# A change to a kernel

A Trainium2 kernel in Tile. Each change is traced through the code before it is run; then its result is given, and at the end why.

## The inputs

From the reference program:

~~~python
D_MODEL = 1024
BATCH = 1
SEQ = 1024
DEPTH = 1
ML_HEADS = 4
ML_DIM = 64
ML_WIDTH = ML_HEADS * ML_DIM
ML_CHUNK = 64
CONV_W = 4
DA_HEADS = 4
DA_QK_DIM = 32
DA_V_DIM = 2 * DA_QK_DIM
DA_WIDTH = DA_HEADS * DA_V_DIM
NSA_HEADS = 8
NSA_GROUPS = 2
NSA_REP = NSA_HEADS // NSA_GROUPS
NSA_DIM = 64
NSA_WIDTH = NSA_HEADS * NSA_DIM
NSA_KV = NSA_GROUPS * NSA_DIM
CMP_BLOCK = 32
CMP_STRIDE = 16
CMP_HIDDEN = 4 * NSA_DIM
SEL_BLOCK = 64
SEL_TOPK = 16
WINDOW = 512
Q_BLOCK = 128
D_MIX = ML_WIDTH + DA_WIDTH + NSA_WIDTH
D_FF = 4 * D_MODEL
EPS = 1e-6
FORCE_SCORE = 1e4
IN_SIZES = (ML_WIDTH, ML_WIDTH, ML_WIDTH, ML_WIDTH, ML_HEADS, ML_HEADS,
            2 * DA_HEADS * DA_QK_DIM, 2 * DA_HEADS * DA_QK_DIM, DA_WIDTH,
            NSA_WIDTH, NSA_KV, NSA_KV, NSA_KV, NSA_KV, NSA_KV, NSA_KV, 3 * NSA_HEADS)
IN_COLS = sum(IN_SIZES)
kernel_name = 'hybrid_mlstm_diffattn_nsa_block'
F32 = jnp.float32
_drawn_inputs = setup_inputs
def setup_inputs(seed: int = 0) -> dict:
    key = jax.random.key(seed)
    ks = jax.random.split(key, 18)
    def nrm(k, shape, scale):
        return jax.random.normal(k, shape, F32) * scale
    x = nrm(ks[0], (BATCH, SEQ, D_MODEL), 1.0)
    norm1 = 1.0 + nrm(ks[1], (DEPTH, D_MODEL), 0.02)
    w_in = nrm(ks[2], (DEPTH, D_MODEL, IN_COLS), D_MODEL ** -0.5)
    ml_conv = nrm(ks[3], (DEPTH, CONV_W, 2 * ML_WIDTH), CONV_W ** -0.5)
    ig_bias = nrm(ks[4], (DEPTH, ML_HEADS), 0.1)
    fg_bias = jnp.linspace(3.0, 6.0, ML_HEADS, dtype=F32)[None, :] + nrm(ks[5], (DEPTH, ML_HEADS), 0.01)
    ml_gate_bias = jnp.concatenate([ig_bias, fg_bias], axis=-1)
    ml_norm = 1.0 + nrm(ks[6], (DEPTH, ML_WIDTH), 0.02)
    da_lambda = nrm(ks[7], (DEPTH, 4, DA_QK_DIM), 0.1)
    da_norm = 1.0 + nrm(ks[8], (DEPTH, DA_WIDTH), 0.02)
    nsa_pe = nrm(ks[9], (DEPTH, 2, CMP_BLOCK, NSA_DIM), 0.1)
    nsa_w1 = nrm(ks[10], (DEPTH, 2, CMP_BLOCK * NSA_DIM, CMP_HIDDEN), (CMP_BLOCK * NSA_DIM) ** -0.5)
    nsa_w2 = nrm(ks[11], (DEPTH, 2, CMP_HIDDEN, NSA_DIM), CMP_HIDDEN ** -0.5)
    w_out = nrm(ks[12], (DEPTH, D_MIX, D_MODEL), D_MIX ** -0.5)
    norm2 = 1.0 + nrm(ks[13], (DEPTH, D_MODEL), 0.02)
    w_ff1 = nrm(ks[14], (DEPTH, D_MODEL, D_FF), D_MODEL ** -0.5)
    w_ff2 = nrm(ks[15], (DEPTH, D_FF, D_MODEL), D_FF ** -0.5)
    final_norm = 1.0 + nrm(ks[16], (D_MODEL,), 0.02)
    return {'x': x, 'norm1': norm1, 'w_in': w_in, 'ml_conv': ml_conv, 'ml_gate_bias': ml_gate_bias,
            'ml_norm': ml_norm, 'da_lambda': da_lambda, 'da_norm': da_norm, 'nsa_pe': nsa_pe,
            'nsa_w1': nsa_w1, 'nsa_w2': nsa_w2, 'w_out': w_out, 'norm2': norm2,
            'w_ff1': w_ff1, 'w_ff2': w_ff2, 'final_norm': final_norm}
def setup_inputs(seed=0):
    import zlib
    import numpy as np
    out = dict(_drawn_inputs(seed))
    spreads = {}
    factors = {'ml_norm': 83.631,
     'da_norm': 110.864,
     'nsa_pe': 38.638,
     'norm2': 12.252,
     'final_norm': 23.56,
     'nsa_w1': 3.465,
     'nsa_w2': 2.956}
    for name, (base, spread) in spreads.items():
        noise = np.random.default_rng([zlib.crc32(name.encode()), seed]).standard_normal(out[name].shape)
        drawn = base * np.exp(spread * noise) if base else spread * noise
        out[name] = jnp.asarray(drawn.astype(out[name].dtype))
    for name, factor in factors.items():
        out[name] = (out[name] * factor).astype(out[name].dtype)
    return out
~~~

## The kernel

This version passes the check below. Parts that the changes do not touch are left out, as marked.

~~~python
import math
from contextlib import ExitStack
import concourse.bass as bass
import concourse.tile as tile
from concourse import mybir
from concourse._compat import with_exitstack
F32 = mybir.dt.float32
F32R = mybir.dt.float32r
BF16 = mybir.dt.bfloat16
AF = mybir.ActivationFunctionType
ALU = mybir.AluOpType
AX = mybir.AxisListType
PSUM = bass.MemoryType.PSUM
P = 128
S = 1024
D = 1024
NT = S // P
KT = D // P
# ... lines 19 to 21 left out
LAM_INIT = 0.8 - 0.6 * math.exp(-0.3 * 0)
C_MLQ, C_MLK, C_MLV, C_MLO, C_MLI = 0, 256, 512, 768, 1024
C_DAQ, C_DAK, C_DAV = 1032, 1288, 1544
C_NSQ, C_KC, C_VC, C_KS, C_VS, C_KW, C_VW, C_NSG = 1800, 2312, 2440, 2568, 2696, 2824, 2952, 3080
# ... lines 26 to 49 left out
):
# ... lines 51 to 53 left out
    w_in_r = w_in[0].rearrange("(kt p) c -> p kt c", p=P)
    w_out_r = w_out[0].rearrange("(kt p) c -> p kt c", p=P)
    w1_r = w_ff1[0].rearrange("(kt p) c -> p kt c", p=P)
    w2_r = w_ff2[0].rearrange("(kt p) c -> p kt c", p=P)
    def rows_bc(src, n, off=0):
# ... lines 59 to 68 stand in the diff
    def unit(name, shape=(P, 1024), dt=F32):
        v = up.tile([P, UW], dt, tag="u", name=name)[:, 0:math.prod(shape[1:])]
        return v.rearrange("p (a b) -> p a b", a=shape[1]) if len(shape) == 3 else v
    groups = {}
    turns = {}
    def bank(name, shape=(P, 512), tag="d"):
# ... lines 75 to 77 left out
        return mm.tile(list(shape), F32, tag=f"p{i}", name=name, bufs=1)
# ... lines 79 to 82 left out
    def merge(*streams):
        done = [0.0] * len(streams)
        pos = [0] * len(streams)
        total = [sum(c for c, _ in st) / w for st, w in streams]
        while True:
            live = [i for i, (st, _) in enumerate(streams) if pos[i] < len(st)]
            if not live:
                return
            i = min(live, key=lambda z: done[z] / max(total[z], 1e-9))
            c, fn = streams[i][0][pos[i]]
            pos[i] += 1
            done[i] += c
            fn()
    def merged(*streams):
        res = []
        def rec(c, fn):
            return c, (lambda: res.append((c, fn)))
        merge(*[([rec(c, fn) for c, fn in st], w) for st, w in streams])
        return res
    def small(name, n, dt=F32, p=P, bufs=None):
        return sm.tile([p, n], dt, tag=name, name=name, bufs=bufs)
    def hi_lo(src, hi, lo, scale=1.0):
        nc.scalar.activation(hi, src, AF.Copy, scale=scale)
# ... lines 106 to 109 left out
    ident = const.tile([P, P], F32, name="ident")
# ... lines 111 to 117 left out
    def rstd_of(name, ss, n, width):
        v = small(name + "_v", n)
        nc.vector.tensor_scalar(v, ss, 1.0 / width, EPS, op0=ALU.mult, op1=ALU.add)
        r = small(name + "_r", n)
        nc.gpsimd.tensor_tensor(r, v, mhalf[:, :n], op=ALU.pow)
        return r
    def norm_pre(name, xt, g_bc, t):
        junk = unit(f"{name}_j{t}")
        ss = small("n_ss", 1)
# ... lines 127 to 130 left out
    def norm_post(name, xs, dst_hi, dst_lo, t):
        h, tt = t // 4, t % 4
        for z in range(2):
            pt = bank(f"{name}_pt{t}_{z}", (P, 4, P))
            for k in range(4):
                kt = 4 * z + k
                nc.tensor.transpose(pt[:, k, :], xs[:, kt * P:(kt + 1) * P], ident)
            for u in range(2):
                hi = dst_hi[h][2 * z + u][:, :, tt * P:(tt + 1) * P]
                lo = dst_lo[h][2 * z + u][:, :, tt * P:(tt + 1) * P]
# ... lines 141 to 152 left out
    nc.sync.dma_start(g1, rows_bc(norm1, D))
    def T_mov(tiles, kt, h):
        return tiles[h][kt // 2][:, kt % 2, :]
    def T_stat(tiles, kt, t):
        tt = t % 4
        return tiles[t // 4][kt // 2][:, kt % 2, tt * P:(tt + 1) * P]
    NA = 264
    o_sb = [unit(f"o{i}", (P, 4, 256)) for i in range(2)]
# ... lines 161 to 173 stand in the diff
        def load():
            st["raw"] = [unit(f"{name}_raw{q}", (P, 4, NA)) for q in range(2)]
            for q in range(2):
                o = 0
                for c0, c in cols:
                    nc.sync.dma_start(st["raw"][q][:, :, o:o + c], w_in_r[:, 4 * q:4 * q + 4, c0:c0 + c])
                    o += c
        def split():
            st["w"] = [], []
            for q in range(2):
                wh = unit(f"{name}_hi{q}", (P, 4, NA), F32R)
                wl = unit(f"{name}_lo{q}", (P, 4, NA), F32R)
                hi_lo(st["raw"][q][:, :, 0:n], wh[:, :, 0:n], wl[:, :, 0:n])
                if g0 is not None:
                    hi_lo(wg[:, 4 * q:4 * q + 4, g0:g0 + 8], wh[:, :, n:n + 8], wl[:, :, n:n + 8])
                st["w"][0].append(wh)
                st["w"][1].append(wl)
        def tok(t):
            wh, wl = st["w"]
            pt = bank(f"{name}_p{t}")
            i = 0
            for kt in range(KT):
                for a, b in ((hTh, wh), (hTl, wh), (hTh, wl)):
                    nc.tensor.matmul(pt[:, :NA], T_stat(a, kt, t), b[kt // 4][:, kt % 4, :], start=(i == 0), stop=(i == 23))
                    i += 1
            evac(t, pt)
        return [(0.1, load), (0.1, split)] + [(2.7, lambda t=t: tok(t)) for t in range(NT)]
# ... lines 201 to 206 left out
    def evC(t, pt):
# ... lines 208 to 211 left out
    def evD(t, pt):
# ... lines 213 to 224 left out
    pB = proj_tok("pB", [(C_MLV, 256)], 0, evB)
# ... lines 226 to 229 left out
    for t in range(NT):
# ... lines 231 to 234 left out
        if t + 2 < NT:
            xs.append(norm_pre("n1", xts[t + 2], g1, t + 2))
        if t == 5:
            pB[0][1]()
        if t == 7:
            pB[1][1]()
        pA[2 + t]()
# ... lines 242 to 252 stand in the diff
            wh, wl = st["w"]
            pt = bank(f"{name}_p{h}")
            i = 0
            for kt in range(KT):
                for a, b in ((wh, hTh), (wl, hTh), (wh, hTl)):
                    nc.tensor.matmul(pt, a[:, kt, :], T_mov(b, kt, h), start=(i == 0), stop=(i == 23))
                    i += 1
            evac(h, pt)
        return [(0.1, load), (0.1, split), (5.2, lambda: half(0)), (5.2, lambda: half(1))]
    def run(tasks):
        for _, fn in tasks:
            fn()
    def ahead(groups, done=0):
        res = []
        for i, g in enumerate(groups):
            if i == 0:
                res += g[done:2]
                if len(groups) > 1:
                    res.append(groups[1][0])
            body = list(g[2:])
            nxt = []
            if i + 1 < len(groups):
                nxt.append((max(1, len(body) // 2) - 1, groups[i + 1][1]))
            if i + 2 < len(groups):
                nxt.append((max(1, len(body) // 2) - 1, groups[i + 2][0]))
            for z, tsk in enumerate(body):
                res += [f for at, f in nxt if at == z]
                res.append(tsk)
        return res
    cw = const.tile([P, 4, 4], F32, name="cw")
    with nc.allow_non_contiguous_dma("conv weights"):
        for j in range(4):
# ... lines 285 to 292 stand in the diff
            cv = unit(f"mlqk{j}")
            nc.vector.tensor_scalar(cv, zp, cw[:, j, 3:4], None, op0=ALU.mult)
            for d in range(1, 4):
                nc.vector.scalar_tensor_tensor(cv[:, d:S], zp[:, 0:S - d], cw[:, j, 3 - d:4 - d], cv[:, d:S],
                                               op0=ALU.mult, op1=ALU.add)
# ... lines 298 to 315 stand in the diff
                            pattern=[[1, P]], channel_multiplier=-1)
    NR = NT * 4
    identr = mlp.tile([NR, NR], F32R, name="identr", bufs=1)
    nc.vector.tensor_copy(identr, ident[0:NR, 0:NR])
    par = mlp.tile([NR, 2, 64], F32, name="par", bufs=1)
    nc.vector.tensor_reduce(par[:, :, 0:1], ident[0:NR, 0:NR].rearrange("p (n a) -> p a n", a=2), axis=AX.X, op=ALU.add)
    nc.vector.tensor_copy(par[:, :, 1:64], par[:, :, 0:1].to_broadcast([NR, 2, 63]))
    msk = mlp.tile([NR, 2 * NT], F32, name="msk", bufs=1)
    nc.vector.tensor_reduce(msk, ident[0:NR, 0:NR].rearrange("p (n a) -> p n a", a=2), axis=AX.X, op=ALU.add)
    def mrow(name, n=P, p=NR, dt=F32):
        return mlp.tile([p, n], dt, name=name, bufs=1)
# ... lines 327 to 369 left out
        p1 = bank("mlp1", tag="pre")
# ... lines 371 to 377 left out
    def pre_weights():
        p2 = bank("mlp2", tag="pre")
# ... lines 380 to 385 left out
        nc.vector.tensor_tensor(bT, bT, cmf, op=ALU.add)
        nc.scalar.activation(bT, bT, AF.Exp, scale=-1.0)
    def pre_cols():
        pcol = bank("mlcol", tag="pre")
        for i, rows in enumerate((er, uT, bT)):
            nc.tensor.transpose(pcol[:, i * NR:(i + 1) * NR], rows, ident[0:NR, 0:NR])
        nc.vector.tensor_copy(cols.rearrange("p a c h -> p (a c h)"), pcol[:, 0:3 * NR])
        nc.vector.tensor_scalar(cols[:, 1], cols[:, 1], 0.125, None, op0=ALU.mult)
# ... lines 394 to 401 stand in the diff
    def ml_a(c):
        ck = slice(c * P, (c + 1) * P)
        pa = [bank(f"mla{c}_{a}", (P, 4, P), "ma") for a in range(2)]
        for h in range(4):
            nc.tensor.matmul(pa[h % 2][:, 2 + h // 2, :], identr[:, 4 * c + h:4 * c + h + 1].to_broadcast([NR, P]), cm,
# ... lines 407 to 428 left out
    def ml_b(c):
# ... lines 430 to 463 left out
        den = small("mlden", 4)
        nc.vector.scalar_tensor_tensor(den, num[:, :, 64], -1.0, num[:, :, 64], op0=ALU.mult, op1=ALU.max)
        nc.vector.tensor_tensor(den, den, cols[:, 2, c, :], op=ALU.max)
        nc.vector.reciprocal(den, den)
        y = mlp.tile([P, 256], F32, tag="y", name=f"mly{c}", bufs=2)
        nc.vector.tensor_tensor(y.rearrange("p (h d) -> p h d", h=4), num[:, :, 0:64],
# ... lines 470 to 477 stand in the diff
            ml_tasks.append((2.0, lambda c=c: ml_a(c + 1)))
        ml_tasks.append((2.2, lambda c=c: ml_b(c)))
    def proj_staged(nm, c0, dst, scale):
        d = {}
        def ev(h, pt):
            if h == 0:
                d["h"], d["l"] = unit(nm + "_sh", dt=F32R), unit(nm + "_sl", dt=F32R)
            hs = slice(512 * h, 512 * h + 512)
            hi_lo(pt, d["h"][:, hs], d["l"][:, hs], scale)
            if h == 1:
                nc.sync.dma_start(dst(0), f32(d["h"]))
                nc.sync.dma_start(dst(1), f32(d["l"]))
        return proj_T(nm, c0, ev)
    KH, KL = {}, {}
    def proj_keys(br, c0):
        bi = "sw".index(br)
        def ev(h, pt):
            if h == 0:
# ... lines 496 to 502 stand in the diff
                o = slice(64 - 64 * g, 128 - 64 * g)
                nc.scalar.copy(KH[br, g][r, hs], pt[r, :])
                nc.scalar.copy(KH[br, g][o, hs], pt[r, :])
                nc.vector.tensor_tensor(KL[br, g][0:64, hs], pt[r, :], f32(KH[br, g][r, hs]), op=ALU.subtract)
        return proj_T("k" + br, c0, ev)
    raws = {}
    def proj_cmp(nm, c0):
        def ev(h, pt):
            if h == 0:
                raws[nm] = [unit(f"{nm}T{g}") for g in range(2)]
            for g in range(2):
                dst = raws[nm][g]
                r = slice(64 * g, 64 * g + 64)
                eng = nc.scalar.copy if g == 0 else nc.vector.tensor_copy
                eng(dst[0:64, 512 * h:512 * h + 512], pt[r, :])
                if h == 0:
                    eng(dst[64:128, 0:511], pt[r, 1:512])
                else:
# ... lines 521 to 527 stand in the diff
    vcs = const.tile([P, 2, 2, 64], F32, name="vcs")
    def cmp_setup():
        nc.sync.dma_start(w2c, nsa_w2[0].rearrange("v (k p) d -> p v k d", p=P))
        pe_raw = unit("pe_raw")[0:32, 0:P]
        nc.sync.dma_start(pe_raw, nsa_pe[0].rearrange("v (a b) d -> (v a) (b d)", b=2))
        pe_ps = bank("pe_ps", tag="pre")
        nc.tensor.transpose(pe_ps[:, 0:32], pe_raw, ident[0:32, 0:32])
        nc.vector.tensor_copy(pe2.rearrange("p a b -> p (a b)"), pe_ps[:, 0:32])
        nc.gpsimd.memset(vcs, 0.0)
    def compress(v, nm):
        st = {}
        w1v = nsa_w1[0, v].rearrange("(a p) f -> p a f", p=P)
        def part(a4):
            if a4 == 0:
                st["pb"] = bank(f"cmp{nm}", tag="pre")
                st["w"] = []
                for i in range(2):
                    st["w"].append(unit(f"w1{nm}{i}", (P, 4, 256)))
                    nc.sync.dma_start(st["w"][i], w1v[:, 4 * i:4 * i + 4, :])
            elif a4 < 3:
                st["w"].append(unit(f"w1{nm}{a4 + 1}", (P, 4, 256)))
                nc.sync.dma_start(st["w"][a4 + 1], w1v[:, 4 * a4 + 4:4 * a4 + 8, :])
# ... lines 550 to 556 stand in the diff
                    nc.vector.tensor_scalar(blk[:, g * NCB:(g + 1) * NCB], src[:, o:o + NCB, (2 * a) % 16],
                                            pe2[:, v, a:a + 1], None, op0=ALU.add)
                nc.tensor.matmul(pb[0:2 * NCB, 0:256], blk, w1t[:, aa, :], start=(a == 0), stop=(a == 15))
        def fin():
            pb = st["pb"]
            gl_ = unit(f"gelu{nm}")
            hid, hb, g_t = (gl_[0:2 * NCB, 256 * i:256 * i + 256] for i in range(3))
            nc.scalar.copy(hb, pb[0:2 * NCB, 0:256])
# ... lines 565 to 576 left out
            po = bank(f"cmpo{nm}", tag="pre")
# ... lines 578 to 589 left out
            else:
                for g in range(2):
                    for m in range(2):
                        nc.tensor.matmul(po[0:NCB, g * 64:(g + 1) * 64],
                                         hid[:, m * 2 * NCB + g * NCB:m * 2 * NCB + (g + 1) * NCB],
                                         w2c[:, 1, m, :], start=(m == 0), stop=(m == 1))
                for r in range(2):
                    nc.vector.tensor_scalar(vcs[64 * r:64 * r + NCB, r].rearrange("p g d -> p (g d)"),
# ... lines 598 to 617 stand in the diff
    mlstk.close()
    mdiag = const.tile([P, P], BF16, name="mdiag")
    nc.gpsimd.memset(mdiag, 0.0)
    nc.gpsimd.affine_select(out=mdiag, in_=mdiag, compare_op=ALU.is_ge, fill=NEG, base=0,
                            pattern=[[-1, P]], channel_multiplier=1)
    mtail = const.tile([P, P], BF16, name="mtail")
    nc.gpsimd.memset(mtail, 0.0)
    nc.gpsimd.affine_select(out=mtail, in_=mtail, compare_op=ALU.is_gt, fill=NEG, base=0,
                            pattern=[[1, P]], channel_multiplier=-1)
    mcmp = const.tile([P, NT, 64], BF16, name="mcmp")
    nc.gpsimd.memset(mcmp, 0.0)
    nc.gpsimd.affine_select(out=mcmp, in_=mcmp, compare_op=ALU.is_ge, fill=NEG, base=-31,
# ... lines 630 to 645 stand in the diff
        lam_s = small("lam_s", 2, bufs=1)
        nc.vector.tensor_reduce(lam_s, lp, axis=AX.X, op=ALU.add)
        nc.scalar.activation(lam_s, lam_s, AF.Exp)
        nc.vector.tensor_tensor(nlam, lam_s[:, 1:2], lam_s[:, 0:1], op=ALU.subtract)
        nc.vector.tensor_scalar(nlam, nlam, -LAM_INIT, None, op0=ALU.add)
    dk = {}
    def da_keys(j):
        for jj in range(4):
            K = unit(f"dK{j}{jj}", dt=F32R)
            for b in range(2):
                src = da_d[1, j, b, 32 * jj:32 * jj + 32, :]
                nc.sync.dma_start(f32(K[64 * b:64 * b + 64]), bass.AP(tensor=src.tensor, offset=src.offset,
# ... lines 658 to 664 stand in the diff
                                                                 ap=[[S, 32], [32 * S, 4], [1, P]]))
        st["Q"] = Q
    def da_score(j, qt, hh, st):
        kl = P * (qt + 1)
        if hh == 0:
            st["rden"] = small("da_rden", 2, bufs=4)
            st["att"] = []
        dens = small("da_den", 4, bufs=4)
        ps_ = []
        for m in range(2):
            mp_ = 4 * j + 2 * hh + m
            Q, K = st["Q"][:, 2 * hh + m, :], dk[mp_]
            nm = small("da_nm", 2, bufs=8)
            s_ = []
            for z, n0 in enumerate(range(0, kl, 512)):
                n1 = min(n0 + 512, kl)
                b = bank(f"das{mp_}_{qt}_{z}", tag="ds")
                nc.tensor.matmul(b[:, 0:n1 - n0], Q, K[:, n0:n1], start=True, stop=(n1 < kl))
                if n1 == kl:
                    nc.tensor.matmul(b[:, n1 - n0 - P:n1 - n0], identb, mdiag, start=False, stop=True)
                nc.vector.tensor_reduce(nm[:, z:z + 1], b[:, 0:n1 - n0], axis=AX.X, op=ALU.max, negate=True)
# ... lines 686 to 692 stand in the diff
            ps_.append(p_)
        if kl > 512:
            nc.vector.tensor_tensor(dens[:, 0:2], dens[:, 0:2], dens[:, 2:4], op=ALU.add)
        rden = st["rden"]
        nc.vector.reciprocal(rden[:, hh:hh + 1], dens[:, 0:1])
        cf = small("da_cf", 1, bufs=4)
        nc.vector.reciprocal(cf, dens[:, 1:2])
        nc.vector.scalar_tensor_tensor(cf, cf, dens[:, 0:1], nlam, op0=ALU.mult, op1=ALU.mult)
        nc.vector.scalar_tensor_tensor(ps_[0][:, :kl], ps_[1][:, :kl], cf[:, 0:1], ps_[0][:, :kl],
                                       op0=ALU.mult, op1=ALU.add)
        st["att"].append(ps_[0])
    def da_pv(j, qt, k0, st):
        n = min(4, qt + 1 - k0)
        if k0 == 0:
            st["po"] = bank(f"dao{j}_{qt}", tag="po")
        aT = []
        for hh in range(2):
# ... lines 710 to 716 stand in the diff
            kt = k0 + k
            for hh in range(2):
                h = 2 * j + hh
                nc.tensor.matmul(st["po"][64 * hh:64 * hh + 64, 0:P], dav[kt // 4][:, kt % 4, h * 64:(h + 1) * 64],
# ... lines 721 to 738 stand in the diff
        prev = None
        for qt in range(NT):
            st = sts[qt]
            sc_t = [(0.12 * (qt + 1) + 0.2, lambda qt=qt, hh=hh, st=st: da_score(j, qt, hh, st)) for hh in range(2)]
            if qt + 1 < NT:
                sc_t.insert(0, (0.1, lambda qt=qt: da_query(j, qt + 1, sts[qt + 1])))
            tasks += sc_t if prev is None else merged((sc_t, 1.0), (prev, 1.0))
            prev = [(0.44 * min(4, qt + 1 - k0), lambda qt=qt, k0=k0, st=st: da_pv(j, qt, k0, st))
                    for k0 in range(0, qt + 1, 4)] + [(0.1, lambda qt=qt, st=st: da_fin(j, qt, st))]
        return tasks + prev
    set_banks(d=(0, 1), ds=(2, 3, 4, 5), dt=(6,), po=(7,))
# ... lines 750 to 759 stand in the diff
            src = nq_d[z, 0, :, qt * P:(qt + 1) * P]
            nc.sync.dma_start(f32(dst), bass.AP(tensor=src.tensor, offset=src.offset,
                                                ap=[[S, 64], [64 * S, 8], [1, P]]))
        st["QS"], st["M2"] = QS, M2
        st["nm"] = small("ns_nm", 16, bufs=3)
        st["nm2"] = small("ns_nm2", 16, bufs=3)
        st["cf"] = small("ns_cf", 24, bufs=4)
    def ns_cmp(qt):
        st = ns_st[qt]
# ... lines 769 to 773 left out
            nc.tensor.matmul(o, st["QS"][:, h, :], kcs_h[:, g, :], start=True, stop=False)
            nc.tensor.matmul(o, st["QS"][:, h, :], kcs_l[:, g, :], start=False, stop=False)
            nc.tensor.matmul(o, identb, mcmp[:, qt, :], start=False, stop=True)
# ... lines 777 to 783 stand in the diff
                                 accum_out=dn[:, h:h + 1])
        nc.vector.tensor_scalar(dn, dn, 1e-30, None, op0=ALU.max)
        nc.vector.reciprocal(dn, dn)
        nc.vector.tensor_tensor(dn, dn, gt[:, :, 0], op=ALU.mult)
        nc.vector.tensor_tensor(pc, pc, dn[:, :, None].to_broadcast([P, 8, 64]), op=ALU.mult)
# ... lines 789 to 795 stand in the diff
            nc.tensor.matmul(py[:, h * 64:(h + 1) * 64], pcT[:, h // 2, :], vcs[:, h % 2, h // 4, :],
                             start=True, stop=True)
        nc.scalar.copy(st["y"], py)
    def ns_range(br, qt):
        k0 = 0 if br == "s" else max(0, qt - 4)
        return k0, qt + 1 - k0
    def ns_max(qt):
        st = ns_st[qt]
        tasks = []
        for bi, br in enumerate(("s", "w")):
            k0, nk = ns_range(br, qt)
            kl = nk * P
            for pi, off in enumerate(range(0, kl, 512)):
                w = min(512, kl - off)
                nb = 512 // w
                def piece(h0, bi=bi, br=br, pi=pi, off=off, w=w, nb=nb, k0=k0, kl=kl):
# ... lines 812 to 823 left out
                    dst = (st["nm"] if pi == 0 else st["nm2"])[:, 8 * bi + h0:8 * bi + h0 + n]
                    nc.vector.tensor_reduce(dst, mx_[:, 0:n * w].rearrange("p (h k) -> p h k", h=n), axis=AX.X,
                                            op=ALU.max, negate=True)
                    if pi == 1 and h0 + n >= 8:
                        a = st["nm"][:, 8 * bi:8 * bi + 8]
                        nc.vector.tensor_tensor(a, a, st["nm2"][:, 8 * bi:8 * bi + 8], op=ALU.min)
                for h0 in range(0, 8, nb):
                    tasks.append((0.42 * w * min(nb, 8) / 1000.0 + 0.05, lambda h0=h0, f=piece: f(h0)))
# ... lines 832 to 838 stand in the diff
        tasks.append((0.15, rows))
        return [(0.05, lambda: ns_q(qt))] + tasks + [(3.5, lambda: ns_cmp(qt))]
    def ns_attn(qt):
        st = ns_st[qt]
        units = [(bi, br, k) for bi, br in enumerate(("s", "w")) for k in range(ns_range(br, qt)[1])]
        tasks = []
# ... lines 845 to 851 stand in the diff
                nc.tensor.matmul(s_, KL[br, g][0:66, ks], st["M2"][0:66, gs, :], start=True, stop=False)
                nc.tensor.matmul(s_, KH[br, g][:, ks], st["QS"][:, gs, :], start=False, stop=True)
                nc.scalar.activation(pT[:, g, :], s_, AF.Exp)
            pv = pT.rearrange("p g (r q) -> p (g r) q", r=4)
            if k == nk - 1:
                nc.gpsimd.affine_select(out=pv, in_=pv, compare_op=ALU.is_ge, fill=0.0, base=0,
# ... lines 858 to 862 left out
        def pv_(bi, br, k):
            k0, nk = ns_range(br, qt)
            kt = k0 + k
            pT = st["p", br, k]
            if k == 0:
                st["o", br] = bank(f"nso{br}{qt}", tag="ot")
            for g in (1, 0):
                c0 = P * bi + 64 * g
# ... lines 871 to 888 stand in the diff
            tasks.append((0.9, lambda u=u: score(*u)))
            if i > 0:
                tasks.append((0.9, lambda u=units[i - 1]: pv_(*u)))
        tasks.append((0.9, lambda u=units[-1]: pv_(*u)))
        return tasks
    def ns_fin(qt):
        st = ns_st[qt]
# ... lines 896 to 903 stand in the diff
            nc.tensor.transpose(pt[:, r, :], dsb[:, r, :], ident)
        cf = st["cf"][:, 0:16].rearrange("p (b g r) -> p b g r", b=2, g=2)
        nc.vector.reciprocal(cf, pt.rearrange("p r (b g z) -> p b g r z", b=2, g=2)[:, :, :, :, 0])
        for bi in range(2):
            nc.vector.tensor_tensor(cf[:, bi], cf[:, bi], gt[:, :, :, 1 + bi], op=ALU.mult)
        y = st["y"]
        for bi, br in enumerate(("s", "w")):
# ... lines 911 to 942 stand in the diff
            po = bank(f"wo{part}_{t}_{n}", tag="d")
            i = 0
            for k in range(4):
                for a, b in ((0, 0), (4, 0), (0, 1)):
                    nc.tensor.matmul(po, m_[:, a + k, :], wo[4 * part + k][b][:, ns_], start=(i == 0), stop=(i == 11))
                    i += 1
            nc.vector.tensor_tensor(x2[t][:, ns_], x2[t][:, ns_], po, op=ALU.add)
    def wo_tasks(part, ts):
# ... lines 951 to 954 left out
    set_banks(st=(0, 1), ot=(2,), ch=(3,), mx=(4,), ds=(5, 6), dt=(5, 6), po=(7,))
# ... lines 956 to 963 left out
    for qt in range(NT):
# ... lines 965 to 972 left out
    set_banks(st=(0, 1), ot=(2,), ch=(3,), mx=(4, 5), d=(6, 7))
    later = [sum((fills[q] for q in range(DQ + 1)), [])] + [fills[q] for q in range(DQ + 1, NT)]
    for qt in range(DQ, NT):
# ... lines 976 to 982 left out
    nc.sync.dma_start(g2, rows_bc(norm2, D))
    for t in range(NT):
        xs = norm_pre("n2", x2[t], g2, t)
        if t % 4 == 0:
            for q in range(4):
# ... lines 988 to 994 stand in the diff
    def ff_load(c):
        fs = slice(c * FC, (c + 1) * FC)
        r1 = [unit(f"f1r{c}_{i}", (P, 4, FC)) for i in range(2)]
        res = []
        for i in range(2):
            nc.sync.dma_start(r1[i], w1_r[:, 4 * i:4 * i + 4, fs])
            a = ffp.tile([P, 4, FC], F32R, tag="w1", name=f"f1h{c}_{i}", bufs=6)
            b = ffp.tile([P, 4, FC], F32R, tag="w1", name=f"f1l{c}_{i}", bufs=6)
            hi_lo(r1[i], a, b)
            res.append((a, b))
        return res
    def ff_load2(c):
        res = []
        for i in range(2):
            r2 = unit(f"f2r{c}_{i}")
            nc.sync.dma_start(r2, w2_r[:, 2 * c + i, :])
            a = unit(f"f2h{c}_{i}", dt=F32R)
            b = unit(f"f2l{c}_{i}", dt=F32R)
            hi_lo(r2, a, b)
            res.append((a, b))
        return res
    def ff1(c, w):
        res = []
        for m in range(2):
            ah = unit(f"ah{c}_{m}", dt=F32R)
            al = unit(f"al{c}_{m}", dt=F32R)
            for h in range(2):
                pt = bank(f"ff1_{c}_{m}_{h}")
                i = 0
                for kt in range(KT):
                    wh, wl = (w[kt // 4][z][:, kt % 4, m * P:(m + 1) * P] for z in range(2))
# ... lines 1026 to 1029 left out
                r_ = ffp.tile([P, 512], F32, tag="fr", name=f"fr{c}{m}{h}", bufs=3)
# ... lines 1031 to 1062 left out
    for t in range(NT):
        junk = unit(f"fj{t}")
        ss = small("n_ss", 1)
# ... lines 1066 to 1072 left out
def kernel(**inputs):
# ... lines 1074 to 1080 left out
    for name in _INS:
        a = _np.ascontiguousarray(inputs[name])
        arrays[f"in_{name}_dram"] = a
        args.append(nc.dram_tensor(f"in_{name}_dram", a.shape, _mybir.dt.from_np(a.dtype), kind="ExternalInput").ap())
    for i, (shape, dtype) in enumerate(_OUTS):
        dt = _mybir.dt.from_np(_np.dtype(dtype))
        args.append(nc.dram_tensor(f"out_{i}_dram", shape, dt, kind="ExternalOutput").ap())
# ... lines 1088 to 1091 left out
~~~

## The check

Each version is built for the chip and then run in the instruction-level simulator with its race detector on. The run must end, and the outputs must be finite and agree with the reference within bounds. A version can fail by a data race, a semaphore race, a deadlock, NaN or inf, wrong values, a read of memory that it has not written, or a refusal by the build. The simulator fills memory that was never written with NaN and refuses most reads of bytes that still belong to an earlier tile. Tile gives a tile its slot at its first write; tiles of one tag take their slots in the order in which the code first writes them, while other ready work may be reordered; a deadlock over slots is found when the kernel is built. The race detector takes semaphore waits and drains, with what follows from them, as order. Queue order serves between TensorE's matmuls and transposes, except in the row-tile case below; on another engine it does not order a compute instruction's write after an earlier compute instruction's read, whatever the distance. It also counts as data races, when nothing orders them, two engines on one PSUM bank and 32-partition quadrant, reads included; two matmuls from different row tiles of one tiling mode into one bank and quadrant; and two Pool instructions in which different Q7 cores both read or both write the same 16 partitions, the cores being counted from each operand's start partition. A wait on an engine's compute instruction covers its earlier compute instructions. Most reads of SBUF or PSUM bytes last written under another tensor's name are refused, padding included.

## Change 1, to the kernel above

~~~diff
--- before.py
+++ after.py
@@ -59,10 +59,10 @@
         return bass.AP(tensor=src.tensor, offset=src.offset + off, ap=[[0, P], [1, n]])
     const = ctx.enter_context(tc.tile_pool(name="const", bufs=1))
     sm = ctx.enter_context(tc.tile_pool(name="sm", bufs=3))
-    up = ctx.enter_context(tc.tile_pool(name="up", bufs=37))
+    up = ctx.enter_context(tc.tile_pool(name="up", bufs=32))
     mm = ctx.enter_context(tc.tile_pool(name="mm", bufs=6, space=PSUM))
     dr = ctx.enter_context(tc.tile_pool(name="dr", bufs=1, space=bass.MemoryType.DRAM))
-    ymd_d = dr.tile([S, 512], F32, name="ymd_d")
+    mix_d = dr.tile([2, S, 512], F32, name="mix_d")
     da_d = dr.tile([2, 2, 2, P, S], F32, name="da_d")
     nq_d = dr.tile([2, 4, P, S], F32, name="nq_d")
     UW = 1056
@@ -161,13 +161,15 @@
     dav, vsw = [], []
     gif = const.tile([P, NT, 8], F32, name="gif")
     gns = const.tile([P, NT, 24], F32, name="gns")
+    wstk = ExitStack()
+    wT = wstk.enter_context(tc.tile_pool(name="wT", bufs=2))
     mlstk = ExitStack()
     mlp = mlstk.enter_context(tc.tile_pool(name="mlp", bufs=2, side="right"))
     vaug = mlp.tile([P, NT, 4, 65], F32, name="vaug", bufs=1)
     nc.gpsimd.memset(vaug[:, :, :, 64:65], 1.0)
     gb = const.tile([P, 8], F32, name="gb")
     nc.sync.dma_start(gb, rows_bc(ml_gate_bias, 8))
-    wg = const.tile([P, KT, 24], F32, name="wg")
+    wg = mlp.tile([P, KT, 24], F32, name="wg", bufs=1)
     def proj_tok(name, cols, g0, evac):
         st = {}
         n = sum(c for _, c in cols)
@@ -242,11 +244,11 @@
     def proj_T(name, c0, evac):
         st = {}
         def load():
-            st["raw"] = unit(f"{name}_raw", (P, KT, P))
+            st["raw"] = wT.tile([P, KT, P], F32, tag="raw", name=f"{name}_raw", bufs=2)
             nc.sync.dma_start(st["raw"], w_in_r[:, :, c0:c0 + P])
         def split():
-            wh = unit(f"{name}_hi", (P, KT, P), F32R)
-            wl = unit(f"{name}_lo", (P, KT, P), F32R)
+            wh = wT.tile([P, KT, P], F32R, tag="hi", name=f"{name}_hi", bufs=2)
+            wl = wT.tile([P, KT, P], F32R, tag="lo", name=f"{name}_lo", bufs=2)
             hi_lo(st["raw"], wh, wl)
             st["w"] = wh, wl
         def half(h):
@@ -285,8 +287,11 @@
             nc.sync.dma_start(cw[:, j, :], ml_conv[0].rearrange("w (j p) -> p j w", p=P)[:, j, :])
     mlqk = []
     def ml_conv_silu(j):
-        zp = unit(f"zp{j}")
+        z_ = []
         def ev(h, pt):
+            if h == 0:
+                z_.append(unit(f"zp{j}"))
+            zp = z_[0]
             nc.scalar.copy(zp[:, 512 * h:512 * h + 512], pt)
             if h == 0:
                 return
@@ -298,18 +303,16 @@
             nc.scalar.activation(cv, cv, AF.Silu)
             mlqk.append(cv)
         return proj_T(f"pml{j}", C_MLQ + P * j, ev)
-    gmix = const.tile([P, 512], F32, name="gmix")
-    nc.sync.dma_start(gmix[:, 0:256], rows_bc(ml_norm, 256))
-    nc.sync.dma_start(gmix[:, 256:512], rows_bc(da_norm, 256))
-    nc.vector.tensor_scalar(gmix[:, 256:512], gmix[:, 256:512], 1.0 - LAM_INIT, None, op0=ALU.mult)
-    def head_norm(name, sq, y, dst, goff):
+    gml = mlp.tile([P, 256], F32, name="gml", bufs=1)
+    nc.sync.dma_start(gml, rows_bc(ml_norm, 256))
+    def head_norm(name, sq, y, dst, gain, n):
         nc.vector.tensor_tensor(sq, y, y, op=ALU.mult)
-        ss = small(name + "_hs", 4)
-        nc.vector.tensor_reduce(ss, sq.rearrange("p (h d) -> p h d", h=4), axis=AX.X, op=ALU.add)
-        r = rstd_of("h", ss, 4, 64)
-        y3 = y.rearrange("p (h d) -> p h d", h=4)
-        nc.vector.tensor_tensor(y3, y3, r[:, :, None].to_broadcast([P, 4, 64]), op=ALU.mult)
-        nc.gpsimd.tensor_tensor(dst, y, gmix[:, goff:goff + 256], op=ALU.mult)
+        ss = small(name + "_hs", n)
+        nc.vector.tensor_reduce(ss, sq.rearrange("p (h d) -> p h d", h=n), axis=AX.X, op=ALU.add)
+        r = rstd_of(name, ss, n, 64)
+        y3 = y.rearrange("p (h d) -> p h d", h=n)
+        nc.vector.tensor_tensor(y3, y3, r[:, :, None].to_broadcast([P, n, 64]), op=ALU.mult)
+        nc.gpsimd.tensor_tensor(dst, y, gain, op=ALU.mult)
     tri = mlp.tile([P, P], F32, name="tri", bufs=1)
     nc.gpsimd.memset(tri, 1.0)
     nc.gpsimd.affine_select(out=tri, in_=tri, compare_op=ALU.is_ge, fill=0.0, base=0,
@@ -394,8 +397,10 @@
         nc.vector.tensor_scalar(msk, msk, er[:, P - 1:P], None, op0=ALU.mult)
         nc.tensor.matmul(pcol[:, 128:128 + 2 * NT], par.rearrange("p a m -> p (a m)"), msk, start=True, stop=True)
         nc.vector.tensor_copy(slast.rearrange("p c j -> p (c j)"), pcol[:, 128:128 + 2 * NT])
+    pC = proj_tok("pC", [(C_DAV, 256)], 8, evC)
+    pD = proj_tok("pD", [(C_VS, P), (C_VW, P)], 16, evD)
     pre = [(1.0, f) for f in (pre_gates, pre_cumsum, pre_rows, pre_stab, pre_weights, pre_cols)]
-    merge((ahead([pB] + [ml_conv_silu(j) for j in range(4)], done=2), 1.0), (pre, 1.0))
+    merge((ahead([pB, pC, pD] + [ml_conv_silu(j) for j in range(4)], done=2), 1.0), (pre, 2.0))
     mlq, mlk = mlqk[:2], mlqk[2:]
     cst = [None]
     ml_st = {}
@@ -470,8 +475,8 @@
                                 den[:, :, None].to_broadcast([P, 4, 64]), op=ALU.mult)
         nc.vector.tensor_tensor(y, y, o_sb[c // 4][:, c % 4, :], op=ALU.mult)
         yv = o_sb[c // 4][:, c % 4, :]
-        head_norm("ml", mlp.tile([P, 256], F32, tag="sq", name=f"mlsq{c}", bufs=1), y, yv, 0)
-        nc.sync.dma_start(ymd_d[c * P:(c + 1) * P, 0:256], yv)
+        head_norm("ml", mlp.tile([P, 256], F32, tag="sq", name=f"mlsq{c}", bufs=1), y, yv, gml, 4)
+        nc.sync.dma_start(mix_d[0, c * P:(c + 1) * P, 0:256], yv)
     ml_tasks = [(2.0, lambda: ml_a(0))]
     for c in range(NT):
         if c + 1 < NT:
@@ -496,7 +501,7 @@
                 for g in range(2):
                     KH[br, g] = unit(f"KH{br}{g}", dt=F32R)
                     KL[br, g] = unit(f"KL{br}{g}", dt=F32R)
-                    nc.gpsimd.tensor_copy(KL[br, g][64:96, :], ident[64:96, 64 + bi:65 + bi].to_broadcast([32, S]))
+                    nc.vector.tensor_copy(KL[br, g][64:96, :], ident[64:96, 64 + bi:65 + bi].to_broadcast([32, S]))
             hs = slice(512 * h, 512 * h + 512)
             for g in range(2):
                 r = slice(64 * g, 64 * g + 64)
@@ -521,7 +526,7 @@
                     eng(dst[64:128, 511:1023], pt[r, :])
         return proj_T(nm, c0, ev)
     NCB = 63
-    w2c = const.tile([P, 2, 2, 64], F32, name="w2c")
+    w2c = mlp.tile([P, 2, 2, 64], F32, name="w2c", bufs=1)
     pe2 = const.tile([P, 2, 16], F32, name="pe2")
     kcs_h = const.tile([P, 2, 64], F32R, name="kcs_h")
     kcs_l = const.tile([P, 2, 64], F32R, name="kcs_l")
@@ -550,7 +555,7 @@
             pb, w1t = st["pb"], st["w"][a4]
             for aa in range(4):
                 a = 4 * a4 + aa
-                blk = small("blk", 2 * NCB)
+                blk = mlp.tile([P, 2 * NCB], F32, tag="blk", name=f"blk{nm}{a}", bufs=3)
                 for g in range(2):
                     src = raws[nm][g].rearrange("p (c s) -> p c s", s=16)
                     o = (2 * a) // 16
@@ -598,20 +603,18 @@
                                             po[0:NCB, 0:P], 0.5, None, op0=ALU.mult)
         return [(1.8, lambda a4=a4: part(a4)) for a4 in range(4)] + [(0.5, fin)]
     cmp_setup()
-    pC = proj_tok("pC", [(C_DAV, 256)], 8, evC)
-    pD = proj_tok("pD", [(C_VS, P), (C_VW, P)], 16, evD)
     das = {(n, j): proj_staged(f"da{n}{j}", c0 + P * j, lambda z, n=n, j=j: da_d["qk".index(n), j, z],
                                32.0 ** -0.5 if n == "q" else 1.0) for j in range(2) for n, c0 in (("q", C_DAQ), ("k", C_DAK))}
     nqs = [proj_staged(f"nq{j}", C_NSQ + P * j, lambda z, j=j: nq_d[z, j], 0.125) for j in range(4)]
     kds = [proj_keys("s", C_KS), proj_keys("w", C_KW)]
     gk, gv = proj_cmp("kc", C_KC), proj_cmp("vc", C_VC)
-    fill = [gk, pC, gv, pD, das["q", 0], das["k", 0], das["q", 1], das["k", 1]]
+    fill = [gk, gv, das["q", 0], das["k", 0], das["q", 1], das["k", 1]]
     tk = ahead(fill + nqs + kds)
-    cut_k, cut_v = tk.index(gk[-1]) + 1, tk.index(gv[-1]) + 1
-    cut_d, cut_e = tk.index(pD[-1]) + 1, tk.index(das["k", 1][-1]) + 1
+    cut_k, cut_v, cut_d = (tk.index(g[-1]) + 1 for g in (gk, das["q", 0], das["k", 1]))
     tx = tk[:cut_k] + merged((tk[cut_k:cut_v], 1.0), (compress(0, "kc"), 1.0))
-    tx += merged((tk[cut_v:cut_d], 1.0), (compress(1, "vc"), 1.0)) + tk[cut_d:cut_e]
-    tq = tk[cut_e:]
+    cut_e = tk.index(das["q", 1][-1]) + 1
+    tx += merged((tk[cut_v:cut_e], 1.0), (compress(1, "vc"), 1.0)) + tk[cut_e:cut_d]
+    tq = tk[cut_d:]
     set_banks(d=(0, 1), ma=(2, 3), mn=(4, 5), mk=(6,), pre=(7,))
     run(tx[:5])
     merge((tx[5:], 1.0), (ml_tasks, 1.1))
@@ -630,16 +633,18 @@
                             pattern=[[P, NT], [-16, 64]], channel_multiplier=1)
     ones32 = const.tile([P, 32], F32, name="ones32")
     nc.vector.memset(ones32, 1.0)
-    wstk = ExitStack()
-    wk = wstk.enter_context(tc.tile_pool(name="wk", bufs=2, side="right"))
-    def half(name, shape, dt=F32):
-        return wk.tile(shape, dt, tag="h", name=name, bufs=9)
-    yda = []
+    dstk = ExitStack()
+    wkd = dstk.enter_context(tc.tile_pool(name="wkd", bufs=2, side="right"))
+    gda = wkd.tile([P, 256], F32, name="gda", bufs=1)
+    nc.sync.dma_start(gda, rows_bc(da_norm, 256))
+    nc.vector.tensor_scalar(gda, gda, 1.0 - LAM_INIT, None, op0=ALU.mult)
+    def dtile(name, shape, tag, dt=F32):
+        return wkd.tile(shape, dt, tag=tag, name=name, bufs={"big": 5, "hd": 3, "dq": 2}[tag])
     nlam = const.tile([P, 1], F32, name="nlam")
     def da_lam():
-        lam_in = half("lam_in", [P, P], F32)
+        lam_in = dtile("lam_in", [P, P], "hd")
         nc.sync.dma_start(lam_in, rows_bc(da_lambda, P))
-        lam_p = half("lam_p", [P, P], F32)
+        lam_p = dtile("lam_p", [P, P], "hd")
         l4 = lam_in.rearrange("p (a d) -> p a d", a=4)
         lp = lam_p[:, 0:64].rearrange("p (a d) -> p a d", a=2)
         nc.vector.tensor_tensor(lp, l4[:, 0:4:2, :], l4[:, 1:4:2, :], op=ALU.mult)
@@ -658,7 +663,7 @@
                                                                      ap=[[0, 2], [S, 32], [1, S]]))
             dk[4 * j + jj] = K
     def da_query(j, qt, st):
-        Q = half(f"dQ{j}_{qt}", [P, 4, P], F32R)
+        Q = dtile(f"dQ{j}_{qt}", [P, 4, P], "dq", F32R)
         for i in range(4):
             src = da_d[0, j, i % 2, :, qt * P:(qt + 1) * P]
             nc.sync.dma_start(f32(Q[32 * i:32 * i + 32]), bass.AP(tensor=src.tensor, offset=src.offset,
@@ -686,7 +691,7 @@
                 s_.append((b, n0, n1))
             if len(s_) == 2:
                 nc.vector.tensor_tensor(nm[:, 0:1], nm[:, 0:1], nm[:, 1:2], op=ALU.min)
-            p_ = wk.tile([P, S], F32, tag="big", name=f"dap{mp_}_{qt}", bufs=5) if j == 0 else unit(f"dap{mp_}_{qt}")
+            p_ = dtile(f"dap{mp_}_{qt}", [P, S], "big")
             for z, (b, n0, n1) in enumerate(s_):
                 nc.scalar.activation(p_[:, n0:n1], b[:, 0:n1 - n0], AF.Exp, bias=nm[:, 0:1],
                                      accum_out=dens[:, 2 * z + m:2 * z + m + 1])
@@ -710,7 +715,7 @@
             pt = bank(f"daT{j}_{qt}_{k0}_{hh}", tag="dt")
             for k in range(n):
                 nc.tensor.transpose(pt[:, k * P:(k + 1) * P], st["att"][hh][:, (k0 + k) * P:(k0 + k + 1) * P], ident)
-            a_ = half(f"daPT{j}_{qt}_{k0}_{hh}", [P, 512], F32)
+            a_ = dtile(f"daPT{j}_{qt}_{k0}_{hh}", [P, 512], "hd")
             nc.scalar.copy(a_[:, :n * P], pt[:, :n * P])
             aT.append(a_)
         for k in range(n):
@@ -721,18 +726,14 @@
                                  aT[hh][:, k * P:(k + 1) * P], start=(kt == 0), stop=(kt == qt))
     def da_fin(j, qt, st):
         po = st["po"]
-        oT = half(f"daoT{j}_{qt}", [P, P], F32)
+        oT = dtile(f"daoT{j}_{qt}", [P, P], "hd")
         nc.scalar.copy(oT, po[:, 0:P])
         nc.tensor.transpose(po[:, P:2 * P], oT, ident)
-        if j == 0 and qt % 4 == 0:
-            yda.append(unit(f"yda{qt // 4}", (P, 4, 256)))
-        yv = yda[qt // 4][:, qt % 4, :]
-        nc.vector.tensor_tensor(yv[:, j * P:(j + 1) * P].rearrange("p (h d) -> p h d", h=2),
-                                po[:, P:2 * P].rearrange("p (h d) -> p h d", h=2),
+        y = dtile(f"day{j}_{qt}", [P, 3, P], "hd")
+        nc.vector.tensor_tensor(y[:, 0].rearrange("p (h d) -> p h d", h=2), po[:, P:2 * P].rearrange("p (h d) -> p h d", h=2),
                                 st["rden"][:, :, None].to_broadcast([P, 2, 64]), op=ALU.mult)
-        if j == 1:
-            head_norm("da", half(f"dasq{qt}", [P, 256]), yv, yv, 256)
-            nc.sync.dma_start(ymd_d[qt * P:(qt + 1) * P, 256:512], yv)
+        head_norm("da", y[:, 1], y[:, 0], y[:, 2], gda[:, P * j:P * (j + 1)], 2)
+        nc.sync.dma_start(mix_d[0, qt * P:(qt + 1) * P, 256 + P * j:256 + P * (j + 1)], y[:, 2])
     def da_tasks(j):
         sts = [dict() for _ in range(NT)]
         tasks = [(0.1, lambda: da_query(j, 0, sts[0]))]
@@ -750,10 +751,15 @@
     da_lam()
     da_keys(0)
     merge((tq, 1.0), (da_tasks(0), 1.0))
+    wstk.close()
+    nstk = ExitStack()
+    wkn = nstk.enter_context(tc.tile_pool(name="wkn", bufs=2))
+    def ntile(name, shape, tag):
+        return wkn.tile(shape, F32, tag=tag, name=name, bufs={"pt": 3, "acc": 4, "hc": 3, "ot": 2, "y": 3}[tag])
     ns_st = [dict() for _ in range(NT)]
     def ns_q(qt):
         st = ns_st[qt]
-        st["y"] = half(f"yns{qt}", [P, 512], F32)
+        st["y"] = ntile(f"yns{qt}", [P, 512], "y")
         QS = unit(f"QS{qt}", (P, 8, P), F32R)
         M2 = unit(f"M2{qt}", (P, 8, P), F32R)
         for dst, z in ((QS[0:64], 0), (QS[64:128], 1), (M2[0:64], 0)):
@@ -777,7 +783,7 @@
         nmc = small("nmc", 8)
         nc.vector.tensor_reduce(nmc, sps.rearrange("p (h c) -> p h c", h=8), axis=AX.X, op=ALU.max, negate=True)
         nc.vector.tensor_scalar(nmc, nmc, 1e29, None, op0=ALU.min)
-        pc = half(f"pc{qt}", [P, 8, 64], F32)
+        pc = ntile(f"pc{qt}", [P, 8, 64], "hc")
         dn = small("nsd", 8, bufs=2)
         for h in range(8):
             nc.scalar.activation(pc[:, h, :], sps[:, h * 64:(h + 1) * 64], AF.Exp, bias=nmc[:, h:h + 1],
@@ -789,7 +795,7 @@
         pt = bank(f"nscT{qt}", tag="ch")
         for j in range(4):
             nc.tensor.transpose(pt[:, j * P:(j + 1) * P], pc[:, 2 * j:2 * j + 2, :].rearrange("p a c -> p (a c)"), ident)
-        pcT = half(f"pcT{qt}", [P, 4, P], F32)
+        pcT = ntile(f"pcT{qt}", [P, 4, P], "hc")
         nc.scalar.copy(pcT.rearrange("p j q -> p (j q)"), pt)
         py = bank(f"nscy{qt}", tag="ch")
         for h in range(8):
@@ -832,7 +838,7 @@
         def rows():
             pt = bank(f"nsr{qt}", tag="ch")
             nc.tensor.transpose(pt[0:16, 0:P], st["nm"], ident)
-            mr = small("ns_mr", P, F32R, 16, bufs=2)
+            mr = small("ns_mr", P, F32R, 16, bufs=1)
             nc.vector.tensor_copy(mr, pt[0:16, 0:P])
             for bi in range(2):
                 nc.sync.dma_start(f32(st["M2"][64 + bi:65 + bi, :, :]), f32(mr[8 * bi:8 * bi + 8, :]))
@@ -845,7 +851,7 @@
         def score(bi, br, k):
             k0, nk = ns_range(br, qt)
             ks = slice((k0 + k) * P, (k0 + k + 1) * P)
-            pT = wk.tile([P, 1024], F32, tag="big", name=f"nsp{br}{qt}_{k}", bufs=5).rearrange("p (g c) -> p g c", g=2)
+            pT = ntile(f"nsp{br}{qt}_{k}", [P, 1024], "pt").rearrange("p (g c) -> p g c", g=2)
             for g in range(2):
                 gs = slice(4 * g, 4 * g + 4)
                 s_ = bank(f"nst{br}{qt}_{k}_{g}", tag="st")
@@ -871,18 +877,18 @@
                 nc.tensor.matmul(st["o", br][64 * g:64 * g + 64, :], vsw[kt // 4][:, kt % 4, c0:c0 + 64], pT[:, g, :],
                                  start=(k == 0), stop=(k == nk - 1))
             if nk == 1:
-                st["acc", br] = pT
+                st["acc", br] = [pT[:, g, :] for g in range(2)]
             elif k == 1:
-                acc = unit(f"acc{br}{qt}", (P, 2, 512))
-                nc.gpsimd.tensor_tensor(acc[:, 0], st["p", br, 0][:, 0], pT[:, 0], op=ALU.add)
-                nc.vector.tensor_tensor(acc[:, 1], st["p", br, 0][:, 1], pT[:, 1], op=ALU.add)
+                acc = [ntile(f"acc{br}{qt}_{g}", [P, 512], "acc") for g in range(2)]
+                nc.gpsimd.tensor_tensor(acc[0], st["p", br, 0][:, 0], pT[:, 0], op=ALU.add)
+                nc.vector.tensor_tensor(acc[1], st["p", br, 0][:, 1], pT[:, 1], op=ALU.add)
                 st["acc", br] = acc
             elif k > 1:
                 acc = st["acc", br]
-                nc.gpsimd.tensor_tensor(acc[:, 0], acc[:, 0], pT[:, 0], op=ALU.add)
-                nc.vector.tensor_tensor(acc[:, 1], acc[:, 1], pT[:, 1], op=ALU.add)
+                nc.gpsimd.tensor_tensor(acc[0], acc[0], pT[:, 0], op=ALU.add)
+                nc.vector.tensor_tensor(acc[1], acc[1], pT[:, 1], op=ALU.add)
             if k == nk - 1:
-                oT = half(f"nsoT{br}{qt}", [P, 4, P], F32)
+                oT = ntile(f"nsoT{br}{qt}", [P, 4, P], "ot")
                 nc.scalar.copy(oT.rearrange("p r q -> p (r q)"), st["o", br])
                 st["oT", br] = oT
         for i, u in enumerate(units):
@@ -896,8 +902,8 @@
         gt = gns[:, qt, :].rearrange("p (g r b) -> p g r b", g=2, b=3)
         pd = bank(f"nsd{qt}", tag="ch")
         for i, (br, g) in enumerate((b, g) for b in ("s", "w") for g in range(2)):
-            nc.tensor.matmul(pd[32 * i:32 * i + 32, :], ones32, st["acc", br][:, g, :], start=True, stop=True)
-        dsb = half(f"dsb{qt}", [P, 4, P], F32)
+            nc.tensor.matmul(pd[32 * i:32 * i + 32, :], ones32, st["acc", br][g], start=True, stop=True)
+        dsb = ntile(f"dsb{qt}", [P, 4, P], "hc")
         nc.scalar.copy(dsb.rearrange("p r q -> p (r q)"), pd)
         pt = bank(f"nsdT{qt}", (P, 4, P), "ch")
         for r in range(4):
@@ -911,32 +917,31 @@
             pt = bank(f"nsy{br}{qt}", (P, 4, P), "ch")
             for r in range(4):
                 nc.tensor.transpose(pt[:, r, :], st["oT", br][:, r, :], ident)
-            tmp = half(f"ytmp{br}{qt}", [P, 2, 4, 64], F32)
+            tmp = ntile(f"ytmp{br}{qt}", [P, 2, 4, 64], "hc")
             nc.vector.tensor_tensor(tmp, pt.rearrange("p r (g d) -> p g r d", g=2),
                                     cf[:, bi, :, :, None].to_broadcast([P, 2, 4, 64]), op=ALU.mult)
             nc.gpsimd.tensor_tensor(y, y, tmp.rearrange("p g r d -> p (g r d)"), op=ALU.add)
+        nc.sync.dma_start(mix_d[1, qt * P:(qt + 1) * P, :], y)
         if dbg and qt in (0, 5, 7):
             dbg(f"yns{qt}", y)
     x2 = []
     wo = {}
     def wo_load(kt):
-        raw = unit(f"wor{kt}")
+        raw = dtile(f"wor{kt}", [P, 1024], "big")
         nc.sync.dma_start(raw, w_out_r[:, kt, :])
         hi, lo = unit(f"woh{kt}", dt=F32R), unit(f"wol{kt}", dt=F32R)
         hi_lo(raw, hi, lo)
         wo[kt] = hi, lo
     def wo_part(part, t):
         if part == 0:
-            src = half(f"ymd{t}", [P, 512], F32)
-            nc.sync.dma_start(src, ymd_d[t * P:(t + 1) * P, :])
             x2.append(unit(f"x2_{t}"))
             nc.sync.dma_start(x2[t], x[t * P:(t + 1) * P, :])
-        else:
-            src = ns_st[t]["y"]
+        src = dtile(f"mix{part}_{t}", [P, 512], "dq")
+        nc.sync.dma_start(src, mix_d[part, t * P:(t + 1) * P, :])
         pt = bank(f"mT{part}_{t}", (P, 4, P), "ch")
         for k in range(4):
             nc.tensor.transpose(pt[:, k, :], src[:, k * P:(k + 1) * P], ident)
-        m_ = unit(f"mT{part}_{t}", (P, 8, P), F32R)
+        m_ = dtile(f"mT{part}_{t}", [P, 8, P], "big", F32R)
         hi_lo(pt, m_[:, 0:4, :], m_[:, 4:8, :])
         for n in range(2):
             ns_ = slice(512 * n, 512 * n + 512)
@@ -988,7 +993,8 @@
                 h2h[t // 4][q] = unit(f"h2h{t // 4}_{q}", (P, 2, 512), F32R)
                 h2l[t // 4][q] = unit(f"h2l{t // 4}_{q}", (P, 2, 512), F32R)
         norm_post("n2", xs, h2h, h2l, t)
-    wstk.close()
+    nstk.close()
+    dstk.close()
     ffp = ctx.enter_context(tc.tile_pool(name="ffp", bufs=2, side="right"))
     FC = 256
     NF = DFF // FC
~~~

### Trace

1. Hunks in order.
 - Pools: `up` goes from 37 to 32 slots of 4224 B; `ymd_d` becomes `mix_d` [2, S, 512].
 - `wT`: new left-side pool, closed by `wstk`. `wg` moves to `mlp`. `proj_T` uses tags `raw`/`hi`/`lo`, 2 each.
 - `ml_conv_silu`: `zp` is taken inside `ev`. `gmix` splits into `gml` (mlp) and `gda` (wkd). `head_norm` takes `gain, n`.
 - `pC`, `pD` move ahead of the conv projections; `pre` weight becomes 2.0.
 - `KL` row fill moves from Pool to VectorE; `w2c`, `blk` go to `mlp`; the `cut_*` indices change.
 - DA: pool `wkd` with `big` 5, `hd` 3, `dq` 2. NSA: pool `wkn` with `pt` 3, `acc` 4, `hc` 3, `ot` 2, `y` 3; `ns_mr` goes to 1 buffer.
 - `wo`: sources are reread from `mix_d`; `raw` and `m_` take `big`.

2. Pool order. On the left `wT` opens after `up` and closes at `wstk.close()`, after `merge((tq, 1.0), ...)`, the last `proj_T` work; then `wkn` opens. On the right `mlp` closes before `wkd` opens. Closing is last-in first-out per side. On the printed lines `w2c`, `blk` and `wg` are used only in `cmp_setup`, `compress` and `split`, all run by `merge((tx[5:], 1.0), (ml_tasks, 1.1))` or earlier, hence before `mlstk.close()`.

3. `wT` rotation. `ahead` emits load0, split0, load1; then before half(0) of group i come split(i+1) and load(i+2). Live `hi`: groups i and i+1, two. Live `raw`: i+1 is consumed by its split, then i+2 arrives, two. The last trip has nothing to prefetch. Two buffers carry this.

4. Do 32 `u` slots starve the ML phase? hT takes 16, `o_sb` 2, `mlqk` 4. If `evC`/`evD` (left out) take units, `dav` and `vsw` add 4: 26. `gk` adds 2 raws, `gv` 2. With the merge weights, `das["q", 0]` half 0 comes after part(2) of compress, with one `w1` tile left: 26+2+2+1+2 = 33. That is one over in code order.

5. Following that: the staged tile waits, but part(3) needs no new unit (`elif a4 < 3`); it uses `blk`, `pb` and the loaded `w1`. Other ready work may go ahead, so part(3) finishes and gives back the `w1` tile and both `kc` raws. The staged pair then fits. No cycle.

6. The pre phase: hT 16 + `o_sb` 2 + `pB` 4 + `pC` raw 2 and hi/lo 4 + `pD` raw 2 = 30. Later `mlqk` 4, one `zp`, `dav`/`vsw` 4 give 27 with hT and `o_sb`.

7. End of `tq`: hT 16, `dav`/`vsw` 4, `dk` 4, `KH`/`KL` 8: exactly 32. The staged nq pairs leave after their DMAs, which depend on nothing later. `p_` and yda no longer use units. It fits exactly.

8. The output and FFN phases: `yda`, `acc`, `m_`, `wor` and the j=1 `p_` left `up`, more than five slots' relief around NSA. In the FFN, x2 8 + h2 16 + f2 4 + ah/al 4 = 32, and the r1/r2 tiles wait for earlier readers. The loop is left out, so whether its order needs more cannot be shown.

9. Small tags. `big`: att(qt) 2, hh0 2 shrinking to 1, hh1 2: five at most. `hd`: two `a_`, then `oT` and `y`; each task releases its own. `dq`: Q(qt), Q(qt+1). `pt`: score s0, s1, s2 precede pv(s1), which frees s0 by the adds: three. At qt=0 s0 and w0 stay until `ns_fin`. `acc` holds four (two branches, two halves) and `ot` two until `ns_fin(qt)`, which takes only `hc`, `ns_cf` and banks. These close on the printed lines; where `ns_fin` is called is left out.

10. Values. `y[:, 0]` is [P,128], `n=2`, `d=64`, the gain is `gda[:, P*j:P*(j+1)]` and columns `256 + P*j`: heads 2j and 2j+1, as before. `mix_d[0]` is columns 0–511, `mix_d[1]` the NSA half; `wo[4 * part + k]` matches. The `mix_d` reads follow tracked writes of a DRAM tile. Merge cuts: `gk` precedes compress 0, and `gv` lies before `cut_v`, so raws exist before use. `tx` plus `tq` cover `tk` once.

11. Operand rules. `KL[64:96]` copied from `ident[64:96]` on VectorE has one SBUF input, which the Trainium skill's VectorE page allows without the two-quadrant hazard. `acc` halves are separate tiles, so Pool and VectorE never share one. Pool operands all start at partition 0 and stay in SBUF. The rereads of `mix_d` wait through semaphores; the skill's DMA page says queue order would not suffice, and Tile supplies the wait.

12. Space in the NSA phase, bytes per partition: `up` 32×4224 = 135168. `wkn` 12288+8192+6144+4096+6144 = 36864. `wkd` 20480+6144+4096+1024 = 31744. Sum 203776. Against the 208 KiB (212992) that the skill's SBUF page calls approximately usable, 9216 remain. Printed const: about 5500 (ident 512, mcmp 1024, vcs 1024, gns 768, kcs 1024, the rest small). Printed `sm`: about 3100 (`ns_mr` 512, `ns_cf` 384, small tags at 32 B). That totals about 212400, a few hundred bytes under.

13. The change against the old layout there: −21120 +29696 −3840 −1856 = +2880. Left-out const tiles could use the slack, so the sum is not final. The FFN phase only shrinks, both work pools being closed.

14. Weighing: no race, unwritten read or wrong index was found. The remaining exposures are the space sum (refusal at build) and a slot cycle in unprinted FFN order, neither shown by a line. The riskiest new access is the `mix_d[1]` reread in `wo_part`, closed by the tracked write `nc.sync.dma_start(mix_d[1, ...], y)` in `ns_fin`. A pass is expected, with build refusal the next likeliest.

Verdict before the run: it passes the check (chance of passing: 68 in 100).

### Result

The version deadlocked.

~~~text
DeadlockException: Deadlock detected!
Tile f2l0_1_8229 (needed by I-8231, InstTensorTensor from kernel.py::107) is waiting for a slot of tag 'u' of pool 'up' (bufs=32); all of that tag's slots are held by ah0_0_8084, ah0_1_8146, al0_0_8085, al0_1_8147, f2h0_0_8222, f2h0_1_8228, f2l0_0_8223, f2r0_1_8226, h2h0_0_7851, h2h0_1_7853, h2h0_2_7855, h2h0_3_7857, h2h1_0_7963, h2h1_1_7965, h2h1_2_7967, h2h1_3_7969, h2l0_0_7852, h2l0_1_7854, h2l0_2_7856, h2l0_3_7858, h2l1_0_7964, h2l1_1_7966, h2l1_2_7968, h2l1_3_7970, x2_0_5744, x2_1_5826, x2_2_5935, x2_3_6039, x2_4_6156, x2_5_6240, x2_6_6393, x2_7_6615.
Tile fr111_8351 (needed by I-8352, InstActivation from kernel.py::1037) is waiting for a slot of tag 'fr' of pool 'ffp' (bufs=3); all of that tag's slots are held by fr100_8259, fr101_8289, fr110_8321.
Tile ff2_0_3_1_8436 (needed by I-8437, InstMatmult from kernel.py::1052) is waiting for a slot of tag 'p7' of pool 'mm' (bufs=1); all of that tag's slots are held by ff1_1_1_1_8326.
Tile ff2_0_4_0_8444 (needed by I-8445, InstMatmult from kernel.py::1052) is waiting for a slot of tag 'p0' of pool 'mm' (bufs=1); all of that tag's slots are held by ff2_0_0_0_8380.
Tile ff2_0_4_1_8452 (needed by I-8453, InstMatmult from kernel.py::1052) is waiting for a slot of tag 'p1' of pool 'mm' (bufs=1); all of that tag's slots are held by ff2_0_0_1_8388.
Tile ff2_0_5_0_8460 (needed by I-8461, InstMatmult from kernel.py::1052) is waiting for a slot of tag 'p2' of pool 'mm' (bufs=1); all of that tag's slots are held by ff2_0_1_0_8396.
Tile ff2_0_5_1_8468 (needed by I-8469, InstMatmult from kernel.py::1052) is waiting for a slot of tag 'p3' of pool 'mm' (bufs=1); all of that tag's slots are held by ff2_0_1_1_8404.
Tile ff2_0_6_0_8476 (needed by I-8477, InstMatmult from kernel.py::1052) is waiting for a slot of tag 'p4' of pool 'mm' (bufs=1); all of that tag's slots are held by ff2_0_2_0_8412.
[cut]
~~~

## Trying a fix

The printed part (its tail is cut) first names `f2l0_1` waiting for tag 'u' of `up`. Its 32 holders are eight `x2`, sixteen `h2h`/`h2l`, four `ah0`/`al0`, `f2h0_0`, `f2l0_0`, `f2h0_1` and `f2r0_1`; the split that would free `f2r0_1` needs the missing tile, the 33rd. `fr100` and bank `ff1_1_1_1_8326` show ff1(1) numbered before ff2(0), so `ah1`/`al1` likely precede the release of `ah0`, `al0` and f2: 8+16+4+4+4 = 36. Step 8 counted one `ah`/`al` set. The line `bufs=32` set this off. With this call order a repair can supply four slots during the FFN only; restoring them in `up` would cost space in the tight NSA phase. `ffp` opens after `wkn` and `wkd` close, so `f2h`/`f2l` belong there.

~~~diff
--- before.py
+++ after.py
@@ -1015,6 +1015,6 @@
             r2 = unit(f"f2r{c}_{i}")
             nc.sync.dma_start(r2, w2_r[:, 2 * c + i, :])
-            a = unit(f"f2h{c}_{i}", dt=F32R)
-            b = unit(f"f2l{c}_{i}", dt=F32R)
+            a = ffp.tile([P, 1024], F32R, tag="w2", name=f"f2h{c}_{i}", bufs=4)
+            b = ffp.tile([P, 1024], F32R, tag="w2", name=f"f2l{c}_{i}", bufs=4)
             hi_lo(r2, a, b)
             res.append((a, b))
~~~

`up` then carries 8+16+4+4 = 32 lasting tiles; `f2r` leaves before `ah1` needs its slot, and later raw tiles can wait for ff2(0). Four `w2` slots hold one chunk. They add 16384 B, bringing the printed `ffp` tags to 47104 B, below the 68608 B that `wkn` and `wkd` return. The count is exact, with no spare slot: a lasting unit in a left-out FFN line could break it, and a later fault hidden by the build stop remains possible. Chance of passing: 83 in 100.

The patched version passed the check.

The check passed, so the build found no deadlock and the run showed no second fault; the patched version was not run on a chip. The patch cures the fault and keeps `bufs=32`, giving up 16384 B per partition of FFN space. The count of 36 rests on a left-out call order inferred from tile numbers, and no run tested it alone. By that count, moving `f1r` and `f2r` out of `up` too would spare the raw tiles their wait, but would leave no slot free while all 32 lasting tiles are held.

## Why change 1 failed

A slot comes back only after the last use of its tile. `ff_load2` takes `r2`, `a` and `b` by `unit(...)`, and `hi_lo(r2, a, b)` reads the first to fill the other two, so at its last write all three hold slots of one tag. Before the change, 37 slots covered this peak. The patch gives the two results their own tag, which removes the wait; it does not hide it.

On a chip. The build stops while the instructions are being ordered, so no program exists and nothing reaches a chip.

The trace in hindsight. Step 8 went wrong. It counted "x2 8 + h2 16 + f2 4 + ah/al 4 = 32, and the r1/r2 tiles wait for earlier readers", as if a raw tile never had to hold a slot beside the tiles made from it. `r2 = unit(f"f2r{c}_{i}")` is first written by its DMA, before `a` and `b`. At `i=1` that is two finished tiles plus three: five for `f2`, not four. Its one `ah`/`al` set was short too, if `ff1(1)` writes `ah1`/`al1` before `ff2(0)` has read `ah0`/`al0`, as the tile numbers suggest. A total of 32 finished tiles against 32 slots, with a raw tile of the same tag still to place, was the signal to count the peak.

Step 13's "The FFN phase only shrinks" looked at bytes alone; in slots the phase lost five of its 37 with no FFN tile moved elsewhere. Step 14 did name a slot cycle in the FFN, but as one no line showed. The five `f2` tiles at once follow from the printed lines of `ff_load2`; that `ah0`/`al0` are held at the same moment depends on the order of calls, which is left out and which the message shows.

To carry over. When a pool loses slots, recount every phase that uses its tag, at the worst instant, including a staging tile that must live beside both tiles made from it. A resident total equal to the slot count leaves no room for that staging tile while all residents are held. It is enough only if the staging tile is read out before the last resident is written, or can wait for a release that does not depend on it; the patched version relies on this for the raw tiles still in `up`.
